# A change to a kernel

A Trainium2 kernel in raw Bass. Each change is traced through the code before it is run; then its result is given, and at the end why.

## The inputs

From the reference program:

~~~python
D_MODEL = 1024
BATCH = 1
SEQ = 512
DEPTH = 1
GDN_HEADS = 8
GDN_DK = 128
GDN_DV = 128
SSD_HEADS = 16
SSD_HEADDIM = 64
SSD_GROUPS = 2
SSD_STATE = 128
CONV_K = 4
CHUNK = 64
D_FF = 2816
FFN_CONV_K = 3
EPS = 1e-6
GDN_QK = GDN_HEADS * GDN_DK
GDN_V = GDN_HEADS * GDN_DV
SSD_D = SSD_HEADS * SSD_HEADDIM
SSD_BC = SSD_GROUPS * SSD_STATE
SSD_HPG = SSD_HEADS // SSD_GROUPS
MIX_WIDTH = GDN_V + SSD_D
GDN_CONV_CH = 2 * GDN_QK + GDN_V
SSD_CONV_CH = SSD_D + 2 * SSD_BC
IN_SPLITS = (GDN_QK, GDN_QK, GDN_V, GDN_V, GDN_HEADS, GDN_HEADS,
             SSD_D, SSD_D, SSD_BC, SSD_BC, SSD_HEADS)
D_IN_PROJ = sum(IN_SPLITS)
DEPTH_2 = 2
Q_BLOCK = 128
NORM_EPS = 1e-6
SB_HEADS = 8
SB_HEAD_DIM = 64
SB_WIDTH = SB_HEADS * SB_HEAD_DIM
POOL_WINDOWS = (2, 4, 8, 16)
POOL_GROUPS = len(POOL_WINDOWS)
POOL_WIDTH = D_MODEL - SB_WIDTH
POOL_GROUP_DIM = POOL_WIDTH // POOL_GROUPS
EVEN_IN_WIDTH = 3 * SB_WIDTH + POOL_WIDTH
EVEN_MIX_WIDTH = SB_WIDTH + POOL_WIDTH
GLA_HEADS = 4
def setup_inputs(seed=0):
    out = dict(first_inputs(seed))
    for name, value in second_inputs(seed + 1).items():
        if name != "x":
            out[name + "_2"] = value
    return out
def setup_inputs(seed=0):
    import zlib
    import numpy as np
    out = dict(_drawn_inputs(seed))
    spreads = {}
    factors = {'ffn_conv_b': 2.775,
     'mix_norm_even_2': 5.283,
     'sb_q_gain_2': 8.0,
     'sb_k_gain_2': 8.0,
     'mix_norm_odd_2': 4.386,
     'gla_b_a_2': 26.933,
     'gla_o_gain_2': 23.639,
     'ffn_norm_2': 4.37,
     'ffn_conv_b_2': 8.0}
    for name, (base, spread) in spreads.items():
        noise = np.random.default_rng([zlib.crc32(name.encode()), seed]).standard_normal(out[name].shape)
        drawn = base * np.exp(spread * noise) if base else spread * noise
        out[name] = __import__('jax').numpy.asarray(drawn.astype(out[name].dtype))
    for name, factor in factors.items():
        out[name] = (out[name] * factor).astype(out[name].dtype)
    return out
~~~

## The kernel

This version passes the check below. Parts that the changes do not touch are left out, as marked.

~~~python
from contextlib import ExitStack
import numpy as np
import concourse.bass as bass
from concourse import mybir
F32 = mybir.dt.float32
F32R = mybir.dt.float32r
ALU = mybir.AluOpType
ACT = mybir.ActivationFunctionType
P = 128
S = 512
D = 1024
KD = D // P
F = 2816
KF = F // P
HALF = KF // 2
TILE = 4 * S
# ... lines 17 to 22 stand in the diff
class Columns:
    def __init__(self):
        self.start, self.n = {}, 0
    def add(self, name, n):
        self.start[name] = self.n
        self.n += n
def columns():
    c = Columns()
    for name, n in (("eps", 1), ("g_pre_mix", 8), ("g_post_mix", 8), ("g_pre_ffn", 8), ("g_post_ffn", 8),
                    ("g_even", 8), ("g_odd", 8), ("g_ffn_2", 16), ("ffn", 3 * 44 * 4), ("conv", 24 * 5),
                    ("gdn_norm", 1), ("ssd_conv", 12 * 5), ("ssd_d", 8), ("ssd_norm", 8), ("sb_gain", 2),
                    ("pool_scale", 4), ("gla_b", 4), ("gla_gain", 2),
                    ("rows", 48), ("pool_count", 64)):
        c.add(name, n)
    return c
def program(nc, x_in, w8, w11, par_in, cst_in, small_in, out, plan):
    cols = columns()
    ctx = ExitStack()
    with ctx:
        top = [(nc.sbuf_base + 31) // 32 * 32]
        def fixed(name, shape, dt=F32):
            t = nc.alloc_sbuf_tensor_at(name, shape, dt, offset=top[0])
            top[0] += (4 * shape[1] + 31) // 32 * 32
            return t
        X = fixed("X", [P, KD * S])
        base_h = top[0]
        HH = fixed("HH", [P, KD * S], F32R)
        HL = fixed("HL", [P, KD * S], F32R)
# ... lines 51 to 58 stand in the diff
        assert (base_h - base_w) % LINE == 0
        FREE = top[0] + (base_h - top[0]) % LINE
        TMP = nc.sbuf_usable_end - 6 * TILE
        TMP -= (TMP - base_h) % LINE
        def place(name, n, offset, dt=F32):
            assert offset >= FREE and offset + 4 * n <= nc.sbuf_usable_end, name
            return nc.alloc_sbuf_tensor_at(name, [P, n], dt, offset=offset)
        ident, ones, upper, lower, halves = (cst[:, k * P:(k + 1) * P] for k in range(5))
        neg_lower, neg_ones, hidden = (cst[:, k * P:(k + 1) * P] for k in range(12, 15))
        level = [cst[:, (5 + k) * P:(6 + k) * P] for k in range(7)]
        def col(name, k=0, n=1):
            c = cols.start[name] + k
            return par[:, c:c + n]
        def dcol(name, k):
            return par[:, bass.ds(k + cols.start[name], 1)]
        def tile(t, k):
            return t[:, k * S:(k + 1) * S]
        def dtile(t, k):
            return t[:, bass.ds(k * S, S)]
        sq = [place(f"sq{j}", S, TMP + j * TILE) for j in range(2)]
        hn = [place(f"hn{j}", S, TMP + (2 + j) * TILE) for j in range(2)]
        ln = place("ln", S, TMP + 4 * TILE)
        rs = place("rs", S, TMP + 5 * TILE)
        squares = place("squares", KD * S, FREE + 24 * TILE)
        taps = [place(f"taps{j}", S, TMP + j * TILE) for j in range(4)]
        FH = place("FH", KF * S, FREE, F32R)
        FL = place("FL", KF * S, FREE + KF * TILE, F32R)
# ... lines 86 to 93 stand in the diff
        sems = {}
        def sem(name):
            if name not in sems:
                sems[name] = ctx.enter_context(nc.semaphore(name))
            return sems[name]
        params_in, small_loaded, x_loaded = sem("params_in"), sem("small_loaded"), [sem(f"x_loaded{j}") for j in range(KD // 2)]
        raw_in = [sem(f"raw_in{j}") for j in range(RAW)]
        w_hi_ready, w_lo_ready = sem("w_hi_ready"), sem("w_lo_ready")
        unit_done = sem("unit_done")
        acc_read = sem("acc_read")
        sq_ready, sq_summed, rms_ready = sem("sq_ready"), sem("sq_summed"), sem("rms_ready")
        sq_added = sem("sq_added")
        hn_ready, hh_ready, h_ready = sem("hn_ready"), sem("hh_ready"), sem("h_ready")
        tap_ready, conv_step = sem("tap_ready"), sem("conv_step")
        silu_ready, prod_ready, fh_ready, f_ready = (sem(n) for n in ("silu_ready", "prod_ready", "fh_ready", "f_ready"))
        scaled = sem("scaled")
        x_ready = sem("x_ready")
        ln_ready = sem("ln_ready")
        out_stored = sem("out_stored")
        NORM_COLUMNS, ALL_PARAMS = 9, 16 * 9
        assert cols.start["eps"] == 0 and cols.start["g_pre_mix"] == 1
        def log_exp(act):
            nc.scalar.preload_act_table_set("natural_log_exp_and_others")
        def load_units(sp, src, n0, u0, count):
            kt = src.shape[2] // P
            def group(n0, u0, size, i):
                for j in range(size):
                    u, unit = u0 + j, n0 + j if i is None else i * RAW + (n0 + j)
                    if u >= RAW:
                        sp.wait_ge(w_lo_ready, at(u - RAW + 1, i, RAW))
                    sp.dma_start(raw[u % RAW][:, 0:kt * P],
                                 src[bass.ds(unit, 1), :, :].rearrange("a p c -> p (a c)")
                                 ).then_inc(raw_in[u % RAW], 16)
            head = count % RAW + (RAW if u0 == 0 else 0)
            group(n0, u0, head, None)
            with sp.Fori(0, (count - head) // RAW) as i:
                group(n0 + head, u0 + head, RAW, i)
        def split_hi(act, u, i, per, kt, first=None, behind=SPLIT):
            hi = whi[u % SPLIT] if first is None else first[0]
            act.wait_ge(raw_in[u % RAW], at(16 * (u // RAW + 1), i, 16 * per // RAW))
            if u >= behind and first is None:
                act.wait_ge(unit_done, at(u - behind + 1, i, per))
            nc.scalar.activation(hi[:, 0:kt * P], raw[u % RAW][:, 0:kt * P], ACT.Copy).then_inc(w_hi_ready, 1)
        def split_lo(dve, u, i, per, kt, first=None, behind=SPLIT):
            hi, lo = (whi[u % SPLIT], wlo[u % SPLIT]) if first is None else first
            dve.wait_ge(w_hi_ready, at(u + 1, i, per))
            nc.vector.tensor_tensor(lo[:, 0:kt * P], raw[u % RAW][:, 0:kt * P],
                                    hi[:, 0:kt * P].bitcast(F32), ALU.subtract).then_inc(w_lo_ready, 1)
        def last_splits(split, eng, u, j, kt, nxt):
            if nxt is None:
                split(eng, u, None, 0, kt)
            elif j == 2:
                for m in range(2):
                    split(eng, u + m, None, 0, kt, nxt[m])
            else:
                split(eng, u + 1, None, 0, kt, None, 2 * SPLIT)
        def next_splits(split, eng, c):
            split(eng, c["u"] + 3, None, 0, KD, None, 2 * SPLIT)
            if c["fan"] == 3:
                split(eng, c["u"] + 4, None, 0, KD)
        def accum(c, j):
            spare = c["spare"]
# ... lines 156 to 162 stand in the diff
            pe.wait_ge(w_lo_ready, u0 + n)
            for k in range(KD):
                pe.wait_ge(ready[0], ready[1] + k + 1)
                for j in range(n):
                    a, (wh, wl) = c["spare"][j], (x[:, k * P:(k + 1) * P] for x in w[j])
                    nc.tensor.matmul(a[:, :], wh, tile(hi, k), start=k == 0, stop=False)
                    nc.tensor.matmul(a[:, :], wh, tile(lo, k), start=False, stop=False)
                    last = nc.tensor.matmul(a[:, :], wl, tile(hi, k), start=False, stop=k == KD - 1)
                    if k == KD - 1:
                        last.then_inc(unit_done, 1)
                if after and k in after:
                    after[k]()
        def multiply(pe, u, t, i, per, per_t, kt, hi, lo, start=True, stop=True, ready=None, part=None, c=None):
            w, a, m = u % SPLIT, acc[t % 2], None
            if c and u - c["u"] < len(c["spare"]) + 2:
                m = u - c["u"]
                a = accum(c, m)
            if not part:
                pe.wait_ge(w_lo_ready, at(u + 1, i, per))
                if m is not None:
                    pe.wait_ge(acc_read, c["t"])
                elif start and t >= 2:
                    pe.wait_ge(acc_read, at(t - 1, i, per_t))
            for k in range(kt) if part is None else range(kt * part // 4, kt * (part + 1) // 4):
                if ready:
                    pe.wait_ge(ready[0], ready[1] + k + 1)
                wh, wl = whi[w][:, k * P:(k + 1) * P], wlo[w][:, k * P:(k + 1) * P]
                nc.tensor.matmul(a[:, :], wh, tile(hi, k), start=start and k == 0, stop=False)
                nc.tensor.matmul(a[:, :], wh, tile(lo, k), start=False, stop=False)
                last = nc.tensor.matmul(a[:, :], wl, tile(hi, k), start=False, stop=stop and k == kt - 1)
            if part in (None, 3):
                last.then_inc(unit_done, 1)
        def rms_act(act, summed, r, width):
            act.wait_ge(sq_summed, summed)
            nc.scalar.activation(ln[:, :], ss[:, :], ACT.Ln, scale=1.0 / width, bias=col("eps")).then_inc(ln_ready, 1)
            act.wait_ge(ln_ready, r + 1)
            nc.scalar.activation(rs[:, :], ln[:, :], ACT.Exp, scale=-0.5).then_inc(rms_ready, 1)
        def norm_pe(pe, c):
            pe.wait_ge(params_in, 32)
# ... lines 202 to 209 stand in the diff
        def norm_act(act, c, made):
            for k in range(KD):
                act.wait_ge(*made(k))
                square(act, c, tile(X, k), k, sq, hn[0])
            split_hi(act, 0, None, 0, KD, early[0])
            act.wait_ge(params_in, 32)
            rms_act(act, c["ssum"] + 1, c["rms"], D)
            split_hi(act, 1, None, 0, KD, early[1])
            for k in range(KD):
                act.wait_ge(hn_ready, c["hn"] + k + 1)
                nc.scalar.activation(tile(HH, k), tile(normed_x, k), ACT.Copy).then_inc(hh_ready, 1)
            split_hi(act, 2, None, 0, KD, None, 2 * SPLIT)
        def norm_dve(dve, c, gain):
            for k in range(1, KD):
                dve.wait_ge(sq_ready, c["sq"] + k + 1)
                if k > 1:
                    dve.wait_ge(sq_added, c["add"] + k - 1)
                nc.vector.tensor_tensor(hn[0][:, :], hn[0][:, :], sq[k % 2][:, :], ALU.add).then_inc(sq_added, 1)
            split_lo(dve, 0, None, 0, KD, early[0])
            dve.wait_ge(params_in, 32)
            dve.wait_ge(rms_ready, c["rms"] + 1)
            for k in range(KD + 1):
                if k < KD:
                    nc.vector.scalar_tensor_tensor(out=tile(normed_x, k), in0=tile(X, k), scalar=col(gain[0], gain[1] + k),
                                                   in1=rs[:, :], op0=ALU.mult, op1=ALU.mult).then_inc(hn_ready, 1)
                if k:
                    dve.wait_ge(hh_ready, c["hh"] + k)
                    nc.vector.tensor_tensor(tile(HL, k - 1), tile(normed_x, k - 1), tile(HH, k - 1).bitcast(F32),
                                            ALU.subtract).then_inc(h_ready, 1)
                if k == 1:
                    split_lo(dve, 1, None, 0, KD, early[1])
            split_lo(dve, 2, None, 0, KD)
        POOLED = 4
        def later_act(act, c, gain, made):
            for k in range(KD):
                act.wait_ge(*made(k))
                nc.scalar.activation(tile(HH, k), tile(X, k), ACT.Copy, scale=col(gain[0], gain[1] + k)).then_inc(hh_ready, 1)
                nc.scalar.activation(tile(squares, k), tile(X, k), ACT.Square).then_inc(sq_ready, 1)
            next_splits(split_hi, act, c["next"])
            rms_act(act, c["ssum"] + KD - POOLED + 1, c["rms"], D)
        def ahead_act(act, c, gain, made, k):
            act.wait_ge(*made(k))
            nc.scalar.activation(tile(HH, k), tile(X, k), ACT.Copy, scale=col(gain[0], gain[1] + k)).then_inc(hh_ready, 1)
# ... lines 253 to 269 left out
        def tail_act(act, c, gain, made):
            ahead_act(act, c, gain, made, KD - 1)
            last_splits(split_hi, act, c["next"]["u"] + 1, 3, KD, c["next"]["first"])
            next_splits(split_hi, act, c["next"])
            rms_act(act, c["ssum"] + 2, c["rms"], D)
        def later_low(dve, c, gain, k):
            dve.wait_ge(hh_ready, c["hh"] + k + 1)
            nc.vector.scalar_tensor_tensor(out=tile(HL, k), in0=tile(X, k), scalar=col(gain[0], gain[1] + k),
                                           in1=tile(HH, k).bitcast(F32), op0=ALU.mult,
# ... lines 279 to 323 left out
        def up_act(act, c):
            u0, t0, p0 = c["u"], c["t"], c["pair"]
            def body(g, i):
                def n(base, per):
                    return at(base + per * g, i, per)
                for j in range(4):
                    u, p = u0 + 4 * g + j, p0 + 2 * g + j // 2
                    act.wait_ge(unit_done, n(u0 + j + 1, 4))
                    if g or j == 3:
                        split_hi(act, u + 2, i, 4, HALF if g == KF // 2 - 1 and j >= 2 else KD)
# ... lines 334 to 350 left out
        def up_dve(dve, c):
            u0, t0 = c["u"], c["t"]
            def body(g, i):
                def n(base, per):
                    return at(base + per * g, i, per)
                for j in range(4):
                    scale(dve, c, 4 * g + j, i, 4)
                    if g or j == 3 or (j == 2 and c["fan"] == 2):
                        split_lo(dve, u0 + 4 * g + j + 2, i, 4, HALF if g == KF // 2 - 1 and j >= 2 else KD)
                    a = accum(c, 4 * g + j)
                    k = n((c["ffn"] * 2 * KF + j) * 4, 16)
                    w = (lambda m: col("ffn", k + m)) if i is None else (lambda m: dcol("ffn", k + m))
                    dve.wait_ge(tap_ready, n(c["tap"] + j + 1, 4))
                    nc.vector.scalar_tensor_tensor(out=taps[j][:, 1:S], in0=a[:, 0:S - 1], scalar=w(1),
                                                   in1=taps[j][:, 1:S], op0=ALU.mult,
                                                   op1=ALU.add).then_inc(conv_step, 1)
                    dve.wait_ge(conv_step, n(c["conv"] + j + 1, 4))
                    nc.vector.scalar_tensor_tensor(out=taps[j][:, 2:S], in0=a[:, 0:S - 2], scalar=w(0),
                                                   in1=taps[j][:, 2:S], op0=ALU.mult,
                                                   op1=ALU.add).then_inc(acc_read, 1)
            groups(dve, KF // 2, body, 2)
        def up_pool(pool, c):
            t0, p0 = c["t"], c["pair"]
            def body(g, i):
                def n(base, per):
                    return at(base + per * g, i, per)
                for b in range(2):
                    pool.wait_ge(silu_ready, n(p0 + b + 1, 2))
                    pool.wait_ge(acc_read, n(t0 + 2 * b + 2, 4))
                    nc.gpsimd.tensor_tensor(taps[2 * b][:, :], taps[2 * b][:, :], taps[2 * b + 1][:, :],
                                            ALU.mult).then_inc(prod_ready, 1)
                    pool.wait_ge(fh_ready, n(p0 + b + 1, 2))
                    pair = n(b, 2)
                    o, h = (tile(FL, pair), tile(FH, pair)) if i is None else (dtile(FL, pair), dtile(FH, pair))
                    nc.gpsimd.tensor_tensor(o, taps[2 * b][:, :], h.bitcast(F32), ALU.subtract).then_inc(f_ready, 1)
            groups(pool, KF // 2, body, 2)
        def up_pe(pe, c):
            u0, t0 = c["u"], c["t"]
            def body(g, i):
                if g == 0:
                    first_units(pe, c)
                for j in range(4):
                    m = 4 * g + j
                    if m >= c["fan"]:
                        multiply(pe, u0 + m, t0 + m, i, 4, 4, KD, HH, HL, c=None if i is not None else c)
            groups(pe, KF // 2, body, 2)
        def first_units(pe, c):
            if c["norm"]["ahead"]:
                fan(pe, c, HH, HL, (h_ready, c["h"] - KD), {KD - 2: lambda: squares_pe(pe, c["norm"], hn[0])})
                last_square_pe(pe, c["norm"], sq)
                return
            pe.wait_ge(w_lo_ready, c["u"] + 1)
            busy(c["spare"][0], c["first"][0][0], 18)
            fan(pe, c, HH, HL, (h_ready, c["h"] - KD), {KD - 2: lambda: later_pe(pe, c["norm"], POOLED, KD - 1)})
            later_pe(pe, c["norm"], KD - 1)
        def back_pe(pe, c, kt, units, hi, lo, ready, square=False, first=None, begun=0):
            u0, t0 = c["u"], c["t"]
            per = 4 // units
            def body(g, i):
                for j in range(4):
                    h = j % units
                    multiply(pe, u0 + 4 * g + j, t0 + per * g + j // units, i, 4, per, kt,
                             hi[h] if isinstance(hi, tuple) else hi[:, h * kt * S:(h + 1) * kt * S],
                             lo[h] if isinstance(lo, tuple) else lo[:, h * kt * S:(h + 1) * kt * S],
                             start=h == 0, stop=h == units - 1,
                             ready=(ready[0], ready[1] + h * kt) if g == 0 and j < max(units, begun) else None,
                             part=3 if g == 0 and j < begun else None)
                    if first and g == 0 and j == 0:
                        first()
                    if square and g == 2 * units - 1 and j == 2:
                        squares_pe(pe, c, hn[0])
            groups(pe, 2 * units, body)
            if square:
                last_square_pe(pe, c, sq)
        def back_act(act, c, kt, units, kt_next, y=None, ahead=None):
            log_exp(act)
            def body(g, i):
                for j in range(4):
                    act.wait_ge(unit_done, at(c["u"] + 4 * g + j + 1, i, 4))
                    k = 4 * g // units + j // units
                    if y and j % 2:
                        square(act, c, acc[(c["t"] + k) % 2][:, :], k, sq, hn[0])
                    u, last = c["u"] + 4 * g + j + 2, g == 2 * units - 1 and j >= 2
                    if last and ahead and j == 3:
                        continue
                    if last and kt_next:
                        last_splits(split_hi, act, u, j, kt_next, c["next_first"])
                    elif not last:
                        split_hi(act, u, i, 4, kt)
                    if ahead and (j + 1) % units == 0:
                        ahead_act(act, *ahead, k)
            groups(act, 2 * units, body, 2 * units - 1 if y or ahead else 1)
        def back_dve(dve, c, kt, units, kt_next, dst=None, ahead=None):
            per = 4 // units
            def body(g, i):
# ... lines 446 to 465 left out
        GH, GC, CH = 4, 8, 64
        off = [FREE]
        def scratch(name, tiles):
            t = place(name, tiles * S, off[0])
            off[0] += tiles * TILE
# ... lines 471 to 475 left out
        gla_decay = place("gla_decay", GH * GC, FREE + 43 * TILE)
        gla_abs, gla_min, gla_cum, gla_exp0, gla_exp1 = (place(n, S, TMP + k * TILE) for k, n in
                                                         enumerate(("gla_abs", "gla_min", "gla_cum", "gla_exp0", "gla_exp1")))
        gla_exp = [gla_exp0, gla_exp1]
        gla_sq = [place(f"gla_sq{j}", S, FREE + j * TILE) for j in range(8)]
        gla_rs = [place(f"gla_rs{j}", S, at) for j, at in enumerate((FREE + 16 * TILE, FREE + 17 * TILE, TMP, TMP + TILE))]
        PH, PL = place("PH", KD * S, FREE + 8 * TILE, F32R), place("PL", KD * S, FREE + 34 * TILE, F32R)
# ... lines 483 to 561 left out
        def gla_dve(dve, c):
            u0, t0 = c["u"], c["t"]
            def lo(j):
# ... lines 565 to 571 left out
            lo(0)
            dve.wait_ge(g_reset, 2)
            for h in range(GH):
                lo(K0 + h)
# ... lines 576 to 593 left out
            for j in range(2 * GH):
                lo(V0 + j)
# ... lines 596 to 598 left out
            for h in range(GH):
                lo(Q0 + h)
# ... lines 601 to 627 left out
            for j in range(KD - 2):
                lo(R0 + j)
# ... lines 630 to 634 left out
            for k in range(KD):
                if k == 4:
                    low(k - 1)
                    lo(R0 + KD - 2)
# ... lines 639 to 666 left out
        def gla_pe(pe, c):
            u0, t0 = c["u"], c["t"]
            def mult(j):
                multiply(pe, u0 + j, t0 + j, None, 0, 0, KD, HH, HL, c=c)
# ... lines 671 to 709 left out
            def keys_values(i):
# ... lines 711 to 714 left out
                for h in range(GH):
                    for m in range(2):
                        lo = CH * m
                        last = nc.tensor.matmul(bank[2 * m + h // 2][:, (h % 2) * 256:(h % 2 + 1) * 256],
                                                gla_ktok[lo:lo + CH, h * S + i * P:h * S + (i + 1) * P],
                                                gla_vtok[lo:lo + CH, i * D + h * 256:i * D + (h + 1) * 256],
# ... lines 721 to 726 left out
            for j in range(2 * GH):
                if j == 2 * GH - 2:
                    head_sums(0)
                    head_sums(1)
                    for part in range(4):
                        multiply(pe, u0 + R0 + j, t0 + R0 + j, None, 0, 0, KD, HH, HL, c=c, part=part)
# ... lines 733 to 742 left out
        off[0] = FREE
        NP, HD = 4, 64
        MH = place("MH", KD * S, off[0], F32R)
        ML = place("ML", KD * S, off[0] + KD * TILE, F32R)
        off[0] += 2 * KD * TILE
# ... lines 748 to 756 left out
        sb_qgain = place("sb_qgain", 1, TMP - 32)
        sb_rs, sb_ln = scratch("sb_rs", 1), scratch("sb_ln", 1)
        b_const, b_hi, b_bound, b_lo = (sem("sb_" + n) for n in ("constants_ready", "high_ready", "bounded_ready", "low_ready"))
        off[0] += TILE
        sb_cr = place("sb_cr", S, off[0] - TILE, F32R)
        ident_r, neg_lower_r, neg_ones_r, hidden_r = (sb_cr[:, k * P:(k + 1) * P] for k in range(4))
        off[0] += TILE
        assert off[0] <= TMP
        sb_f, sb_r = (place(n, 28 * S, FREE + 16 * TILE, dt) for n, dt in (("sb_f", F32), ("sb_r", F32R)))
# ... lines 766 to 865 left out
        def sb_dve(dve, c):
            u0, t0 = c["u"], c["t"]
            def lo(j):
# ... lines 869 to 897 left out
            for j in range(3):
                lo(j)
            turned(0)
            lo(3)
            turned(1)
            turned(2)
            for j in range(4):
                lo(4 + j)
# ... lines 906 to 911 left out
            lo(8)
# ... lines 913 to 915 left out
            lo(9)
# ... lines 917 to 988 left out
        def sb_pe(pe, c):
            u0, t0 = c["u"], c["t"]
            def mult(j):
                multiply(pe, u0 + j, t0 + j, None, 0, 0, KD, HH, HL, c=c)
# ... lines 993 to 1042 left out
                for kb in range(4):
                    for j in range(2):
                        h, r = 2 * i + j, slice(HD * j, HD * j + HD)
                        last = nc.tensor.matmul(bank[4][r, span(kb)], sb_vtok[:, kb * S + h * HD:kb * S + (h + 1) * HD],
                                                of_block(sb_f, W_AT, (j, kb)), start=kb == 0, stop=kb == 3, skip_group_check=True)
                last.then_inc(b_o, 1)
            def turn_v(j):
                pe.wait_ge(acc_read, t0 + j + 1)
                if j >= 2:
                    pe.wait_ge(b_vcopied, j - 1)
                turn(pe, bank[j % 2], tile(sb_vf, j % 2)).then_inc(b_vturned, 1)
            first_units(pe, c)
            mult(3)
            turn_v(0)
            for j in range(4):
                mult(4 + j)
                if j == 0:
                    turn_v(1)
                    turn_v(2)
                if j == 1:
                    turn_v(3)
                if j >= 2:
                    project_pool(j - 2)
            mult(8)
            project_pool(2)
            mult(9)
            sum_qk(0)
            project_pool(3)
            mult(10)
            sum_qk(1)
            pe.wait_ge(b_vcopied, 4)
            pe.wait_ge(b_const, 2)
            def later_unit(u):
                if u < 16:
                    if u >= 12:
                        pe.wait_ge(b_ln, u - 9)
                    mult(u)
            nxt = c["project"]
            def begin(m, part):
                if part == 0:
                    pe.wait_ge(b_ln, 7 + m)
                multiply(pe, nxt["u"] + m, nxt["t"] + m, None, 0, 0, KD, MH, ML, ready=(h_ready, nxt["h"] - KD), part=part)
            pe.wait_ge(w_lo_ready, u0 + 12)
            busy(bank[0], whi[(u0 + 11) % SPLIT], 12)
            for i in range(NP):
                last = i == NP - 1
                scores(i)
                later_unit(11 + 2 * i)
                if last:
                    begin(0, 2)
                if i:
                    values(i - 1)
                sums(i, SUMMED[0:3])
                if last:
                    begin(1, 0)
                    begin(1, 1)
                sums(i, SUMMED[3:7])
                if not last:
                    sum_qk(2 + 2 * i)
                sums(i, SUMMED[7:8])
                if not last:
                    sum_qk(3 + 2 * i)
                later_unit(12 + 2 * i)
                if i == NP - 2:
                    begin(0, 0)
                    begin(0, 1)
            values(NP - 1)
            begin(1, 2)
        NC, NH = S // P, 8
        off[0] = FREE
        def scratch1(name, n, dt=F32):
            t = place(name, n * S, off[0], dt)
            off[0] += n * TILE
            assert off[0] <= FREE + 32 * TILE
            return t
        O = place("O", 8 * S, FREE + 32 * TILE)
        DL = place("DL", 8 * S, FREE + 32 * TILE, F32R)
        DH = place("DH", 8 * S, FREE + 40 * TILE, F32R)
        Y1 = place("Y1", 8 * S, FREE + 24 * TILE)
        sq1 = [place(f"sq1_{j}", S, FREE + (20 + j) * TILE) for j in range(2)]
        tab0 = FREE + 48 * TILE
        t_soft, t_ld, t_exp = (place(n, k, tab0 + 4 * o) for n, k, o in (
            ("t_soft", 128, 0), ("t_ld", 96, 128), ("t_exp", 288, 224)))
        t_nbe, t_beta, t_neg, t_sum, t_negsum = (raw[0][:, KD * P + o:KD * P + o + k] for k, o in (
            (32, 0), (32, 32), (24, 64), (32, 88), (32, 120)))
        conv_out = scratch1("conv_out", 4)
        l_tab, l_arg, l_soft = (place("l_" + n, S, FREE + k * TILE) for k, n in enumerate(("tab", "arg", "soft")))
# ... lines 1130 to 1192 left out
        def begin_pe(pe, c):
            for k in range(KD):
# ... lines 1195 to 1202 left out
                for m in range(2):
                    a, (wh, wl) = bank[3 + m], (x[:, k * P:(k + 1) * P] for x in early[m])
                    if k == 0:
                        pe.wait_ge(w_lo_ready, m + 1)
                    nc.tensor.matmul(a[:, :], wh, tile(HH, k), start=k == 0, stop=False)
                    nc.tensor.matmul(a[:, :], wh, tile(HL, k), start=False, stop=False)
                    last = nc.tensor.matmul(a[:, :], wl, tile(HH, k), start=False, stop=k == KD - 1)
                    if k == KD - 1:
                        last.then_inc(unit_done, 1)
        def chunk_sums_pe(pe):
            pe.wait_ge(a_dve, 4)
            for k, m in enumerate((upper, ones, lower)):
                nc.tensor.matmul(bank[1][:, 96 * k:96 * k + 96], m, t_ld[:, :], start=True, stop=True).then_inc(a_pe, 1)
        def at_tile(name, k, n=1):
            return place(name, n * S, FREE + k * TILE)
# ... lines 1218 to 1235 left out
        AM, QK, QD, KN = (at_tile("l_" + n, 8 + 8 * k, 8) for k, n in enumerate(("am", "qk", "qd", "kn")))
        conv_q, conv_k = [at_tile(f"l_q{j}", 40 + j) for j in range(2)], [at_tile(f"l_k{j}", 42 + j) for j in range(2)]
        l_sq, l_rs = [at_tile(f"l_sq{j}", 44 + j) for j in range(2)], [at_tile(f"l_rs{j}", 46 + j) for j in range(2)]
        l_qn, l_gb, l_e, l_eu, l_eg = (at_tile("l_" + n, 3 + k) for k, n in enumerate(("qn", "gb", "e", "eu", "eg")))
        l_blk, l_tmp, l_inv = at_tile("l_blk", 0, 2), at_tile("l_tmp", 2), small
        conv_v, l_z = at_tile("l_v", 40), [at_tile(f"l_z{j}", 42 + 2 * j) for j in range(2)]
        l_xt = [at_tile(f"l_xt{j}", k) for j, k in enumerate((45, 41, 43))]
        l_x, l_m, l_yt, l_small, l_t, l_vb, l_kd = (at_tile("l_" + n, k) for n, k in (
            ("x", 46), ("m", 47), ("yt", 5), ("small", 6), ("t", 7), ("vb", 3), ("kd", 4)))
        l_ors = place("l_ors", S, tab0 + 512 * 4)
# ... lines 1246 to 1254 left out
        BATCHES = ((0, 1, 2), (3, 4, 5), (6, 7))
        BATCH_AT = (0, 64, 0)
# ... lines 1257 to 1285 left out
        def prep_act(act, c):
# ... lines 1287 to 1297 left out
            split_hi(act, u0 + 4, None, 0, KD, None, 2 * SPLIT)
            tables_act(act)
            beta_act(act)
            for h in range(1, NH + 1):
# ... lines 1302 to 1310 left out
                for k, (conv, n) in enumerate(((conv_q, 1), (conv_k, 2))):
                    act.wait_ge(acc_read, t0 + 2 * p + n + 1)
                    nc.scalar.activation(conv[p % 2][:, :], conv[p % 2][:, :], ACT.Silu).then_inc(s_step, 1)
                for k, conv in enumerate((conv_q, conv_k)):
# ... lines 1315 to 1428 left out
        def prep_pe(pe, c):
            def unit(n, part=None):
                multiply(pe, c["u"] + n, n % 2 if n in (3, 4) else c["t"] + n, None, 0, 0, KD, HH, HL, part=part)
# ... lines 1432 to 1668 left out
        def heads_pe(pe, c):
            def unit(n, part):
                multiply(pe, c["u"] + n, c["t"] + n, None, 0, 0, KD, HH, HL, part=part)
# ... lines 1672 to 1783 left out
            multiply(pe, c["u"] + 36, c["t"] + 36, None, 0, 0, KD, HH, HL)
        def load_l1(sp, c):
            place_of = [4 * h + j for h in range(NH) for j in (1, 2)] + [3, 4, 7] + [
                4 * h + j for k in range(NH - 2) for h, j in ((k + 1, 4), (k + 2, 3))] + [4 * (NH - 1) + 4] + list(range(33, 53))
            def block_rows(h):
                batch = next(b for b in range(3) if h in BATCHES[b])
                first = BATCH_AT[batch] + 16 * BATCHES[batch].index(h)
                return slice(first, first + 16)
# ... lines 1792 to 1817 left out
            for n, k in enumerate(place_of, 1):
# ... lines 1819 to 1916 left out
        def rest_pe(pe, c, k, part=None):
            u, t, _ = unit_counts(c, k)
            multiply(pe, u, t, None, 0, 0, KD, HH, HL, part=part)
        def ssd_act(act, c):
# ... lines 1921 to 1926 left out
            def chunks(g, first):
                log_exp(act)
                decays(4 * g)
                for k in range(NC):
                    if k < NC - 1:
                        decays(4 * g + k + 1)
                    rest_act(act, c, first + k)
# ... lines 1934 to 1937 left out
                for k in range(NC):
                    rest_silu(act, c, first + k, d_zs)
# ... lines 1940 to 1966 left out
            def high(g):
                for k in range(4):
                    act.wait_ge(d_o, 4 * g + k + 1)
                    nc.scalar.activation(tile(HH, 4 * g + k), sd_x[g][k], ACT.Copy).then_inc(hh_ready, 1)
# ... lines 1971 to 1978 left out
        def ssd_dve(dve, c):
# ... lines 1980 to 1994 left out
            def chunks(g, first):
                masked(g, 0)
                steps(g, 0)
                for k in range(NC):
# ... lines 1999 to 2023 left out
                    rest_dve(dve, c, first + k)
# ... lines 2025 to 2060 left out
            def low(g):
                for k in range(4 * g, 4 * g + 4):
                    dve.wait_ge(hh_ready, c["hh"] + 8 + k + 1)
                    nc.vector.tensor_tensor(tile(HL, k), sd_x[g][k % 4], tile(HH, k).bitcast(F32), ALU.subtract).then_inc(h_ready, 1)
# ... lines 2065 to 2101 left out
        def ssd_pe(pe, c):
# ... lines 2103 to 2121 left out
            def chunks(g, first):
                for k in range(NC):
# ... lines 2124 to 2126 left out
                    else:
                        rest_pe(pe, c, first, 0)
                        rest_pe(pe, c, first, 1)
                        if g:
                            rest_pe(pe, c, first, 2)
# ... lines 2132 to 2137 left out
                    if k:
                        rest_pe(pe, c, first + k, 0)
                        rest_pe(pe, c, first + k, 1)
                    if k or g == 0:
                        rest_pe(pe, c, first + k, 2)
                    if k == 0:
                        rest_pe(pe, c, first, 3)
# ... lines 2145 to 2161 left out
                    if k:
                        rest_pe(pe, c, first + k, 3)
# ... lines 2164 to 2181 left out
        total1 = place("total1", S, FREE + 22 * TILE)
        def mix_acc(c, k):
            return bank[k - 1] if k in (2, 3) else acc[(c["t"] + k) % 2]
        def mix_act(act, c):
            log_exp(act)
            for m, (k, h) in enumerate(MIX):
# ... lines 2188 to 2197 left out
        def mix_dve(dve, c):
            for m, (k, h) in enumerate(MIX):
# ... lines 2200 to 2210 left out
        def mix_pe(pe, c):
            for m, (k, h) in enumerate(MIX):
                u, w, a = c["u"] + m, (c["u"] + m) % SPLIT, mix_acc(c, k)
# ... lines 2214 to 2216 left out
                hi, lo = ((DH, DL), (HH, HL))[h]
                for j in range(KD):
                    if m in (0, 4):
                        pe.wait_ge(h_ready, c["h"] - 2 * KD + h * KD + j + 1)
                    wh, wl = whi[w][:, j * P:(j + 1) * P], wlo[w][:, j * P:(j + 1) * P]
                    nc.tensor.matmul(a[:, :], wh, tile(hi, j), start=h == 0 and j == 0, stop=False)
                    nc.tensor.matmul(a[:, :], wh, tile(lo, j), start=False, stop=False)
                    last = nc.tensor.matmul(a[:, :], wl, tile(hi, j), start=False, stop=h == 1 and j == KD - 1)
                last.then_inc(unit_done, 1)
                if m == 1:
                    ssd_sums(pe, 1)
                if m == len(MIX) - 2:
                    squares_pe(pe, c, total1)
            last_square_pe(pe, c, sq1)
        def load_mix(sp, c):
            for m, (k, h) in enumerate(MIX):
                u = c["u"] + m
                sp.wait_ge(w_lo_ready, u - RAW + 1)
                sp.dma_start(raw[u % RAW][:, 0:KD * P], w8[c["w8"] + 2 * k + h:c["w8"] + 2 * k + h + 1, :, :].rearrange(
                    "a p c -> p (a c)")).then_inc(raw_in[u % RAW], 16)
        def l1_act(act, c):
            act.wait_ge(params_in, ALL_PARAMS)
            tables_in_act(act, c)
            prep_act(act, c)
            heads_act(act, c)
            ssd_act(act, c)
        def l1_dve(dve, c):
            dve.wait_ge(params_in, ALL_PARAMS)
            prep_dve(dve, c)
            heads_dve(dve, c)
            ssd_dve(dve, c)
        def l1_pool(pool, c):
            prep_pool(pool, c)
            heads_pool(pool, c)
            ssd_pool(pool, c)
        def l1_pe(pe, c):
            prep_pe(pe, c)
            heads_pe(pe, c)
            ssd_pe(pe, c)
        SPARE = {"up": (1, 2, 3, 4, 5), "sb": (2, 3, 4, 5), "gla": (4, 5, 2, 3)}
        FIRST = {("project1", None): 1, ("down", True): 0, ("project", "MH"): 2, ("down", False): 0, ("project", "HH"): 0}
        n = dict(next_first=None, u=-1, t=0, sq=0, rms=0, hn=0, h=0, ffn=0, pair=0, scaled=0, ssum=0, add=0, hh=0, tap=0, conv=0, x=0, w8=0, w11=0)
        made = lambda k: (x_loaded[k // 2], 16)
        stages = []
        LATER = (("sq", KD), ("ssum", KD - POOLED + 1), ("add", POOLED - 1), ("rms", 1), ("hh", KD), ("h", KD))
        AHEAD = (("sq", KD), ("ssum", 2), ("add", KD - 2), ("rms", 1), ("hh", KD), ("h", KD))
        for at_, (kind, arg) in enumerate(plan):
            c = dict(n)
            if kind in SPARE:
                at0 = 8 * FIRST[plan[at_ - 2]]
                c["fan"] = 3 if plan[at_ - 1][0] == "post" else 2
                c["spare"], c["first"] = [bank[b] for b in SPARE[kind]], first_weights[at0]
                stages[-2][2]["next_first"] = first_weights[at0]
                n["norm"]["next"] = c
            if kind == "norm":
                stages.append((kind, arg, c, made))
                for key, more in (("sq", KD), ("ssum", 1), ("add", KD - 1), ("rms", 1), ("hn", KD), ("hh", KD), ("h", KD)):
                    n[key] += more
            elif kind == "later":
                stages.append((kind, arg, c, made))
                stages[-2][2]["norms"] = (c, arg, made)
                c["ahead"] = True
                for key, more in AHEAD:
                    n[key] += more
                n["norm"] = c
            elif kind == "post":
                for key, more in (("rms", 1), ("hn", KD), ("x", KD)):
                    n[key] += more
                made = lambda k, x0=c["x"]: (x_ready, x0 + k + 1)
                later = dict(n)
                later["ahead"] = False
                n["norm"] = later
                stages.append((kind, arg, c, (Y1 if plan[at_ - 1][0] == "project1" else Y, later, made)))
                for key, more in LATER:
                    n[key] += more
            elif kind == "up":
                stages.append((kind, arg, c, None))
                for key, more in (("u", 2 * KF), ("t", 2 * KF), ("w8", 2 * KF), ("ffn", 1), ("pair", KF), ("scaled", 2 * KF),
                                  ("tap", 2 * KF), ("conv", 2 * KF)):
                    n[key] += more
            elif kind == "gla":
                stages.append((kind, arg, c, None))
                for key, more in (("u", 25), ("t", 25), ("w8", 25), ("scaled", 25), ("hn", KD), ("hh", KD), ("h", KD)):
                    n[key] += more
            elif kind == "l1":
                stages.append((kind, arg, c, None))
                for key, more in (("u", 53), ("t", 53), ("w8", 53), ("hh", 2 * KD), ("h", 2 * KD)):
                    n[key] += more
            elif kind == "project1":
                stages.append((kind, arg, c, at_ == len(plan) - 2))
                for key, more in (("u", 2 * KD), ("t", KD), ("w8", 2 * KD), ("sq", KD), ("ssum", 2), ("add", KD - 2)):
                    n[key] += more
            elif kind == "sb":
                stages.append((kind, arg, c, None))
                for key, more in (("u", 16), ("t", 16), ("w8", 16), ("scaled", 16), ("hn", KD), ("hh", KD), ("h", KD)):
                    n[key] += more
            elif kind == "project":
                stages[-1][2]["project"] = c
                stages.append((kind, arg, c, at_ == len(plan) - 1))
# ... lines 2316 to 2318 left out
            elif kind == "down":
                stages.append((kind, arg, c, at_ == len(plan) - 1))
# ... lines 2321 to 2325 left out
        def _(sp):
# ... lines 2327 to 2332 left out
            for kind, arg, c, _ in stages:
# ... lines 2334 to 2353 left out
        def _(act):
            log_exp(act)
            for kind, arg, c, more in stages:
# ... lines 2357 to 2374 left out
                elif kind == "down":
                    back_act(act, c, HALF, 2, None if more else KD, Y if arg else None, c.get("norms"))
        @block.vector
        def _(dve):
            for kind, arg, c, more in stages:
                if kind == "norm":
                    norm_dve(dve, c, arg)
                elif kind == "later":
                    later_low(dve, c, arg, KD - 1)
                    last_splits(split_lo, dve, c["next"]["u"] + 1, 3, KD, c["next"]["first"])
# ... lines 2385 to 2399 left out
                elif kind == "down":
                    back_dve(dve, c, HALF, 2, None if more else KD, Y if arg else None, c.get("norms") and c["norms"][:2])
        @block.gpsimd
        def _(pool):
# ... lines 2404 to 2421 left out
        def _(pe):
            for kind, arg, c, more in stages:
# ... lines 2424 to 2435 left out
                elif kind == "project":
                    back_pe(pe, c, KD, 1, *((PH, PL) if arg == "HH" else (MH, ML)), (h_ready, c["h"] - KD),
                            begun=2 if arg == "MH" else 0)
                elif kind == "down":
                    back_pe(pe, c, HALF, 2, FH, FL, (f_ready, c["pair"] - KF), square=arg)
# ... lines 2441 to 2448 left out
def constants():
# ... lines 2450 to 2452 left out
    for b in (1, 2, 4, 8, 16, 32, 64):
        parts.append((p // (2 * b) == f // (2 * b)) & (p // b % 2 == 1) & (f // b % 2 == 0))
# ... lines 2455 to 2458 left out
PLAN = [("norm", ("g_pre_mix", 0)), ("l1", None), ("project1", None), ("post", (("g_post_mix", 0), ("g_pre_ffn", 0))),
# ... lines 2460 to 2462 left out
        ("later", ("g_odd", 0)), ("gla", None), ("project", "HH"),
        ("later", ("g_ffn_2", KD)), ("up", 2), ("down", False)]
def kernel(**a):
# ... lines 2466 to 2497 left out
    q, k, v, z, b_a, a_a, z_s, x_s, b_s, c_s, dt_s = np.split(
        a["w_in"], np.cumsum([D, D, D, D, 8, 8, D, D, 2 * P, 2 * P]), axis=1)
    first = [np.concatenate([b_a, a_a, dt_s, np.zeros((D, P - 32), np.float32)], axis=1)]
    first += [tile_of(w, h) for h in range(8) for w in (q, k, v, z)]
    for g in range(2):
        first += [tile_of(b_s, g), tile_of(c_s, g)] + [tile_of(w, 4 * g + j) for w in (x_s, z_s) for j in range(4)]
    q, k, v, pooled = np.split(a["w_in_even_2"], 4, axis=1)
    even = [v, pooled] + [tile_of(w, i) for i in range(4) for w in (q, k)]
    even_out = np.concatenate([a["w_out_even_2"][S:], a["w_out_even_2"][:S]])
    q, k, v, r, low = np.split(a["w_in_odd_2"], [S, 2 * S, 2 * S + D, 2 * S + 2 * D], axis=1)
    odd = [np.pad(low, ((0, 0), (0, P - 16))), k, v, q, r]
    w8 = [np.concatenate(first, axis=1), a["w_out"], pairs(a["w_up"]), np.concatenate(even, axis=1), even_out,
          pairs(ffn_up[0]), np.concatenate(odd, axis=1), a["w_out_odd_2"], pairs(ffn_up[1])]
    arrays = {
        "x": x[0].T.reshape(KD, P, S).transpose(1, 0, 2).reshape(P, -1),
        "w8": np.concatenate([units(w, KD) for w in w8]),
        "w11": np.concatenate([units(w, HALF) for w in (a["w_down"], ffn_down[0], ffn_down[1])]),
# ... lines 2515 to 2522 left out
~~~

## The check

Each version is built for the chip and then run in the instruction-level simulator with its race detector on. The run must end, and the outputs must be finite and agree with the reference within bounds. A version can fail by a data race, a semaphore race, a deadlock, NaN or inf, wrong values, a read of memory that it has not written, or a refusal by the build. The simulator fills memory that was never written with NaN and refuses most reads of bytes that still belong to an earlier tile.

## Change 1, to the kernel above

~~~diff
--- before.py
+++ after.py
@@ -17,6 +17,7 @@
 LINE = 512
 RAW = 4
 SPLIT = 2
+WEIGHTS_AT = (0, 128)
 EPS = 1e-6
 def at(base, i, per):
     return base if i is None else base + per * i
@@ -51,8 +52,13 @@
         Y = nc.alloc_sbuf_tensor_at("Y", [P, KD * S], F32, offset=base_h)
         raw = [fixed(f"raw{j}", [P, HALF * P]) for j in range(RAW)]
         base_w = top[0]
-        whi = [fixed(f"whi{j}", [P, HALF * P], F32R) for j in range(SPLIT)]
-        wlo = [fixed(f"wlo{j}", [P, HALF * P], F32R) for j in range(SPLIT)]
+        split = []
+        for shift in WEIGHTS_AT:
+            top[0] += (base_w + shift - top[0]) % LINE
+            split.append(fixed(f"split{len(split)}", [P, 2 * HALF * P], F32R))
+        def high_low(t, n):
+            return t[:, 0:2 * n:2], t[:, 1:2 * n:2]
+        whi, wlo = zip(*(high_low(t, HALF * P) for t in split))
         par = fixed("par", [P, cols.n])
         cst = fixed("cst", [P, 15 * P])
         small = fixed("small", [P, small_in.shape[1]])
@@ -86,8 +92,8 @@
         assert FREE + 2 * KF * TILE <= TMP
         first_weights = {}
         for at0 in (0, 8, 16):
-            first_weights[at0] = [tuple(place(f"first_{n}{at0}_{j}", KD * P, FREE + (at0 + 4 * j + 2 * m) * TILE, F32R)
-                                        for m, n in enumerate(("hi", "lo"))) for j in range(2)]
+            first_weights[at0] = [high_low(place(f"first{at0}_{j}", 2 * KD * P, FREE + (at0 + 4 * j) * TILE, F32R), KD * P)
+                                  for j in range(2)]
         acc = [ctx.enter_context(nc.psum_tensor(f"acc{j}", [P, S], F32)) for j in range(2)]
         bank = [ctx.enter_context(nc.psum_tensor(f"bank{j}", [P, S], F32)) for j in range(2, 8)]
         ss = bank[0]
@@ -156,7 +162,7 @@
             return spare[j] if j < len(spare) else acc[(c["t"] + j) % 2]
         def busy(out, w, n):
             for _ in range(n):
-                nc.tensor.matmul(out[:, :], w[:, 0:P], w[:, 0:S], start=True, stop=True)
+                nc.tensor.matmul(out[:, :], w[:, 0:P], tile(HH, 0), start=True, stop=True)
         def fan(pe, c, hi, lo, ready, after=None):
             u0, n = c["u"], c["fan"]
             w = [c["first"][j] if j < 2 else (whi[(u0 + j) % SPLIT], wlo[(u0 + j) % SPLIT]) for j in range(n)]
@@ -202,8 +208,7 @@
             pe.wait_ge(sq_added, c["add"] + KD - 1)
             nc.tensor.matmul(ss[:, :], ones, hn[0][:, :], start=True, stop=True).then_inc(sq_summed, 1)
         NARROW = 32
-        early = [tuple(place(f"early_{n}{j}", KD * P, FREE + (24 + 4 * j + 2 * m) * TILE, F32R)
-                       for m, n in enumerate(("hi", "lo"))) for j in range(2)]
+        early = [high_low(place(f"early{j}", 2 * KD * P, FREE + (24 + 4 * j) * TILE, F32R), KD * P) for j in range(2)]
         tab_w = place("tab_w", KD * NARROW, FREE + 17 * TILE)
         normed_x = place("normed_x", KD * S, FREE + 40 * TILE)
         fold = place("fold", NARROW, FREE + 16 * TILE)
~~~

### Trace

1. The hunks, in order.
- Hunk 1: adds `WEIGHTS_AT = (0, 128)`, byte shifts modulo `LINE`.
- Hunk 2: `whi[j]`, `wlo[j]` become step-2 views of one tensor `split{j}`, `[P, 2 * HALF * P]` F32R; `par`, `cst` and `small` move.
- Hunk 3: `first_weights[at0][j]` becomes one interleaved tensor of 2048 elements at `FREE + (at0 + 4j) * TILE`.
- Hunk 4: the moving operand of `busy` changes from `w[:, 0:S]` to `tile(HH, 0)`. No semaphore changes.
- Hunk 5: `early[j]` is interleaved the same way at `FREE + (24 + 4j) * TILE`.

2. Layout of `split`. `HALF * P` = 1408 elements, 5632 bytes = 11 × 512. Each `split` holds 11264 bytes = 22 × 512. For shift 0 the pad is 0, so `split0` starts at `base_w`. For shift 128, `(128 - 11264) % 512` = 128, so `split1` starts at `base_w + 11392`. The total is 22656 bytes against 22528. `base_w` is unmoved, so `assert (base_h - base_w) % LINE == 0` holds as before.

3. Does the growth break an assert? `FREE` rounds `top[0]` up to a line, so it moves by 0 or 512 bytes. `TMP` does not move. `assert FREE + 2 * KF * TILE <= TMP` needs 44 × 2048 = 90112 bytes, while `tab0 = FREE + 48 * TILE` and `l_ors` (ending at `FREE` + 50 tiles = 102400 bytes) lie higher and are held by `place` against `sbuf_usable_end`. The sizes of `small` and the usable end are not printed, so the total cannot be formed. A refusal here is possible but is not shown.

4. Footprints of `first` and `early`. The old hi half covered tiles `at0 + 4j` and the next (4096 bytes), the old lo half the two after it. The new tensor covers the same four tiles, 8192 bytes. `early0` takes tiles 24 to 27 and `early1` tiles 28 to 31, as before. The union is unchanged, but the ScalarE write of hi now reaches the tiles that only the VectorE write of lo reached. The lo write follows `dve.wait_ge(w_hi_ready, ...)`, so it gains no exposure in the old hi tiles. For the hi write: `early` is written in `norm_act`, the first stage, before `Y1` or `squares` are used at tile 24. For `first`, `split_hi` skips the `unit_done` wait, and `back_act` supplies `act.wait_ge(unit_done, ...)` just above. In "project" with `HH`, `at0` = 0 gives tiles 0 to 7, while `PH` starts at tile 8. In "project" with `MH`, `at0` = 16 gives tiles 16 to 23, beyond `MH`/`ML` at 0 to 15. In "down", `at0` = 0 overlaps `FH` tiles 0 to 7, which belong to half `h` = 0 (tiles 0 to 10). The `first` writes come at `j == 2` of the last group, after the wait for the last `h` = 0 unit, so all eight tiles are free together. For "project1", `at0` = 8, the call lies in omitted lines of `mix_act`.

5. Interleaved indices. `hi[:, 0:kt * P]` with kt = 8 covers elements 0, 2, ..., 2046 and lo covers 1, ..., 2047; with kt = 11 the last are 2814 and 2815 of 2816. `whi[w][:, k * P:(k + 1) * P]` at k = 7 is elements 1792 to 2046. Each hi element pairs with the same `raw` element as its lo neighbour. The ring order stands: hi waits for `unit_done` of unit u − 2, which follows the matmuls reading both halves, and lo waits for hi. Offsets of 4 bytes meet element alignment. Whether a step-2 float32r stationary operand or write is accepted, the Trainium skill does not say; this stays open as a build risk.

6. `busy` in `first_units`. The lines are `pe.wait_ge(w_lo_ready, c["u"] + 1)` and then 18 matmuls reading `tile(HH, 0)`. This path runs when `ahead` is False, after a "post" stage. The writer of tile 0 is `later_act`: `activation(tile(HH, k), tile(X, k), ...)` after `act.wait_ge(*made(k))`, that is `x_ready`, incrementing `hh_ready`. The first TensorE wait that covers this write is `pe.wait_ge(ready[0], ready[1] + k + 1)` on `h_ready` inside `fan`, which comes after `busy`.

7. Does `w_lo_ready >= u + 1` order the read against that write? Unit `c["u"]` is `first[0]`, split by `last_splits` at `j == 2` in the projection or down stage before "post", as `stages[-2][2]["next_first"]` shows. That increment occurs before the post norm, so before `later_act` writes `HH`. It orders the read after nothing of that write.

8. Is the read ordered before the write instead? The write waits for `x_ready`, which depends on the post norm's statistics, hence on `sq_summed` from `last_square_pe`. In `back_pe` that call is the last one, and `mix_pe` ends with it as well. `busy` is issued after that matmul and increments nothing. So ScalarE's chain starts from a TensorE instruction earlier than `busy`, and no semaphore that this write waits for marks the end of the 18 reads. Any TensorE branch for "post" would be in omitted lines; `first_units` itself calls `later_pe` only inside and after `fan`, so the printed code places no wait on this norm's `hh_ready` or `h_ready` before `busy`. The Trainium skill, "Trainium Architecture — The Big Picture", states that engines run independently and are ordered only by semaphores. The read of `HH` tile 0 by TensorE and the write by ScalarE are unordered.

9. Could the read fail first as a stale read? `Y` aliases `HH` (`offset=base_h`) and is the destination for `down` with `arg` True. After that stage the bytes were last written under `Y`, so the `busy` ahead of the "sb" stage would read them as `HH`. That is the second non-ahead site. The first is "up" 0, after "project1", whose post uses `Y1`. There `HH` tile 0 was last written under its own name by `high(g)` in `ssd_act` and read by `mix_pe` after `h_ready`. So the first site holds valid data and shows only the missing order.

10. `busy(bank[0], whi[(u0 + 11) % SPLIT], 12)` in `sb_pe`. `HH` was read by `mult(3)` to `mult(10)` after `fan` waited on `h_ready`, and the mixer output goes to `MH`. Later `HH` writes follow `unit_done` counts of later matmuls, and matmuls complete in program order by the Trainium skill, "TensorE: Matmul & The Clock Gate". This site is closed.

11. Values. The output of `busy` is overwritten by `start=k == 0` in `fan`, so results would not change. The fault is one of ordering alone.

12. Weighing. A refusal for space or for the strided float32r operands would come first, but no printed line shows one. The unordered pair of steps 6 to 8 exists on every schedule at the first "up" stage, ahead of the stale read of step 9. The forecast is a data race on `HH` tile 0 between `busy` and `later_act`.

Verdict before the run: it fails with a data race (chance of passing: 17 in 100).

### Result

The version failed with a data race.

~~~text
RaceCondition: Single-core race (core 0)
WRITE(HH_50) without proper synchronization with prior op READ(HH_50) which is PE instruction #2376, but this WRITE is only synchronized with PE instructions through #2358.
Prior Instruction I-10440 :  PE Matmult out=[dt.float32@bank3_set:[[512, 128], [1, 512]]] in=[dt.float32r@HH_50_set:[[4096, 128], [1, 512]], dt.float32r@first8_0_77_set:[[2048, 128], [2, 128]]] start_tensor_calc=True stop_tensor_calc=True tile_size=(128, 128) tile_position=(0, 0) 
Current Instruction I-1987 : ACT Activation wait:S[x_ready]>=1 out=[dt.float32r@HH_50_set:[[4096, 128], [1, 512]]] in=[dt.float32@X_49_set:[[4096, 128], [1, 512]], 0, dt.float32@par_59_set+17:[[914, 128], [1, 1]], 0] func=ActivationFunctionType.Copy  update:S[hh_ready]++1
~~~

## Trying a fix

Step 8 found this fault. PE #2376 (I-10440) is a `busy` matmul reading `tile(HH, 0)` with `first8_0`; ACT I-1987 rewrites that tile, ordered only through PE #2358. A repair needs a contiguous moving operand covered by `w_lo_ready`: `first8_0`. The `sb_pe` site stays on `HH`.

~~~diff
--- before.py
+++ after.py
@@ -91,8 +91,8 @@
         FL = place("FL", KF * S, FREE + KF * TILE, F32R)
         assert FREE + 2 * KF * TILE <= TMP
-        first_weights = {}
+        first_weights, first_tiles = {}, {}
         for at0 in (0, 8, 16):
-            first_weights[at0] = [high_low(place(f"first{at0}_{j}", 2 * KD * P, FREE + (at0 + 4 * j) * TILE, F32R), KD * P)
-                                  for j in range(2)]
+            first_tiles[at0] = [place(f"first{at0}_{j}", 2 * KD * P, FREE + (at0 + 4 * j) * TILE, F32R) for j in range(2)]
+            first_weights[at0] = [high_low(t, KD * P) for t in first_tiles[at0]]
         acc = [ctx.enter_context(nc.psum_tensor(f"acc{j}", [P, S], F32)) for j in range(2)]
         bank = [ctx.enter_context(nc.psum_tensor(f"bank{j}", [P, S], F32)) for j in range(2, 8)]
@@ -161,7 +161,7 @@
             spare = c["spare"]
             return spare[j] if j < len(spare) else acc[(c["t"] + j) % 2]
-        def busy(out, w, n):
+        def busy(out, w, moving, n):
             for _ in range(n):
-                nc.tensor.matmul(out[:, :], w[:, 0:P], tile(HH, 0), start=True, stop=True)
+                nc.tensor.matmul(out[:, :], w[:, 0:P], tile(moving, 0), start=True, stop=True)
         def fan(pe, c, hi, lo, ready, after=None):
             u0, n = c["u"], c["fan"]
@@ -406,5 +406,5 @@
                 return
             pe.wait_ge(w_lo_ready, c["u"] + 1)
-            busy(c["spare"][0], c["first"][0][0], 18)
+            busy(c["spare"][0], c["first"][0][0], c["first_tile"], 18)
             fan(pe, c, HH, HL, (h_ready, c["h"] - KD), {KD - 2: lambda: later_pe(pe, c["norm"], POOLED, KD - 1)})
             later_pe(pe, c["norm"], KD - 1)
@@ -1089,5 +1089,5 @@
                 multiply(pe, nxt["u"] + m, nxt["t"] + m, None, 0, 0, KD, MH, ML, ready=(h_ready, nxt["h"] - KD), part=part)
             pe.wait_ge(w_lo_ready, u0 + 12)
-            busy(bank[0], whi[(u0 + 11) % SPLIT], 12)
+            busy(bank[0], whi[(u0 + 11) % SPLIT], HH, 12)
             for i in range(NP):
                 last = i == NP - 1
@@ -2272,4 +2272,5 @@
                 c["fan"] = 3 if plan[at_ - 1][0] == "post" else 2
                 c["spare"], c["first"] = [bank[b] for b in SPARE[kind]], first_weights[at0]
+                c["first_tile"] = first_tiles[at0][0]
                 stages[-2][2]["next_first"] = first_weights[at0]
                 n["norm"]["next"] = c
~~~

The first 512 interleaved elements hold 256 hi and 256 lo columns, both written before `w_lo_ready` reaches `c["u"] + 1`; `fan` reads the same tensor afterwards, so its later overwriters already wait past `busy`. No count or space total changes. Reading `first0_0` also avoids the stale `HH` bytes of step 9. The main remaining risk is a hidden ordering fault in later stages, where hi writes reach former lo tiles. Chance of passing: 84 in 100.

The patched version passed the check.

The run shows that the simulator finds no race once `first_units` reads `first_tiles[at0][0]`; the patched version was not run on a chip. The patch removes the unordered pair and gives up only the `HH` operand in that call; the interleaving stays. The next writers of `first8_0` and `first0_0` stand in left-out lines, so the try's claim that they wait past `busy` rests on the pass. "A repair needs a contiguous moving operand" is too strong: it needs one ordered against its writers, and no run tried a step-2 moving operand. `sb_pe` still reads `HH`, and passes.

## Why change 1 failed

The rule comes from the Trainium skill, "Trainium Architecture — The Big Picture": engines run independently and are ordered only through semaphores. The passing kernel read `w[:, 0:S]`, weights covered by the `w_lo_ready` wait and read again by later matmuls that increment `unit_done`; it had no such pair.

On a chip (not run) the overlap could occur, but the code discards the product: `fan` restarts `c["spare"][0]` with `start=k == 0`. Only the checker objects.

The trace in hindsight. Steps 6 to 8 decided it. Step 11 is too wide: `fan` overwrites the output of `busy` only for the call in `first_units`, while the call in `sb_pe` writes `bank[0]` after `fan` has run. Step 5 is too wide on the ring: the `split_hi` calls with `2 * SPLIT` wait for unit u − 4, or for none when u is below 4, because unit u − 2 was split into `early` or `first` and not into the ring.

Step 8 rested on left-out lines (the rest of the TensorE stage loop, the call of `rms_act` for "post"); the message bears out that the write is ordered only after earlier TensorE work, through #2358, but it does not say that #2358 is the matmul of `last_square_pe`. Step 4 left "project1" to left-out lines.

The version built and ran, which settles step 3 (space) and, for the build only, step 5 (step-2 float32r operands). The patched version's pass shows that the simulator finds no race in step 4's footprints, and it bears out step 10, since the `busy` in `sb_pe` still reads `HH`. The stale read under `Y` in step 9 was not reached, since the race came first; the patched version lacks it, as the `busy` in `first_units` no longer reads `HH`.

To carry over. When an instruction gets a new operand, even a filler matmul whose result is discarded, find the writers of that operand, both before and after the read. Check that semaphores order the read against each of them, because the existing waits may cover only the old operand.
